# A change to a kernel

A Trainium2 kernel in raw Bass. Each change is traced through the code before it is run; then its result is given, and at the end why.

## The inputs

From the reference program:

~~~python
D_MODEL = 1024
BATCH = 1
SEQ = 256
DEPTH = 2
MEM_LEN = 256
XA_HEADS = 4
XA_HEAD_DIM = D_MODEL // XA_HEADS
D_FF = 256 * ((8 * D_MODEL // 3 + 255) // 256)
BRANCH_W = D_MODEL // 2
S5_GROUP = 16
S5_GROUPS = BRANCH_W // S5_GROUP
S5_STATE = 64
LRU_HEADS = 8
LRU_HEAD_DIM = BRANCH_W // LRU_HEADS
LRU_CONV = 4
LRU_C = 8.0
RW_HEAD_DIM = 64
RW_HEADS = BRANCH_W // RW_HEAD_DIM
RW_DECAY_RANK = 64
RW_A_RANK = 64
RW_GATE_RANK = 128
RW_COLS = 3 * BRANCH_W + RW_DECAY_RANK + RW_A_RANK + RW_GATE_RANK
N_BRANCH = 3
IN_COLS = BRANCH_W + 2 * BRANCH_W + RW_COLS + N_BRANCH * D_MODEL
IN_SPLITS = [BRANCH_W, 2 * BRANCH_W, 3 * BRANCH_W, 3 * BRANCH_W + RW_COLS]
RW_SPLITS = [BRANCH_W, 2 * BRANCH_W, 3 * BRANCH_W, 3 * BRANCH_W + RW_DECAY_RANK,
             3 * BRANCH_W + RW_DECAY_RANK + RW_A_RANK]
ALPHA = (2 * DEPTH) ** 0.25
BETA = (8 * DEPTH) ** -0.25
LN_EPS = 1e-5
RW_GN_EPS = 64e-5
kernel_name = "hybrid_s5_rglru_rwkv7_deepnorm_trunk"
~~~

The reference program's inputs, by name, type and shape:

~~~text
x: float32 [1, 256, 1024]
mem: float32 [1, 256, 1024]
ffn1_wg: float32 [2, 1024, 2816]
ffn1_wu: float32 [2, 1024, 2816]
ffn1_wd: float32 [2, 2816, 1024]
ln1_g: float32 [2, 1024]
ln1_b: float32 [2, 1024]
w_in: float32 [2, 1024, 6400]
s5_lam_re: float32 [2, 32, 64]
s5_lam_im: float32 [2, 32, 64]
s5_log_dt: float32 [2, 32]
s5_b_re: float32 [2, 32, 64, 16]
s5_b_im: float32 [2, 32, 64, 16]
s5_c_re: float32 [2, 32, 16, 64]
s5_c_im: float32 [2, 32, 16, 64]
s5_d: float32 [2, 512]
s5_glu_w1: float32 [2, 512, 1024]
s5_glu_w2: float32 [2, 512, 1024]
lru_conv_w: float32 [2, 4, 512]
lru_conv_b: float32 [2, 512]
lru_wa: float32 [2, 8, 64, 64]
lru_ba: float32 [2, 512]
lru_wx: float32 [2, 8, 64, 64]
lru_bx: float32 [2, 512]
lru_lambda: float32 [2, 512]
lru_w_out: float32 [2, 512, 1024]
rw_mu: float32 [2, 1792]
rw_w0: float32 [2, 512]
rw_w_up: float32 [2, 64, 512]
rw_a0: float32 [2, 512]
rw_a_up: float32 [2, 64, 512]
rw_g_up: float32 [2, 128, 512]
rw_k_k: float32 [2, 512]
rw_k_a: float32 [2, 512]
rw_r_k: float32 [2, 8, 64]
rw_ln_g: float32 [2, 512]
rw_ln_b: float32 [2, 512]
rw_w_out: float32 [2, 512, 1024]
mix_w_out: float32 [2, 1024, 1024]
ln2_g: float32 [2, 1024]
ln2_b: float32 [2, 1024]
xa_wq: float32 [2, 1024, 1024]
xa_wkv: float32 [2, 1024, 2048]
xa_wo: float32 [2, 1024, 1024]
ln3_g: float32 [2, 1024]
ln3_b: float32 [2, 1024]
ffn2_wg: float32 [2, 1024, 2816]
ffn2_wu: float32 [2, 1024, 2816]
ffn2_wd: float32 [2, 2816, 1024]
ln4_g: float32 [2, 1024]
ln4_b: float32 [2, 1024]
~~~

## The kernel

This version passes the check below. Parts that the changes do not touch are left out, as marked.

~~~python
from contextlib import ExitStack
import concourse.bass as bass
import numpy as np
from concourse import mybir
ALU = mybir.AluOpType
ACT = mybir.ActivationFunctionType
AX = mybir.AxisListType
F32 = mybir.dt.float32
F32R = mybir.dt.float32r
P = 128
D = 1024
T = 256
M = 256
# ... lines 14 to 17 left out
ND = D // P
NW = W // P
NT = T // P
H = T // 2
NS = 16
C = 64
# ... lines 24 to 36 left out
EDEC = float(np.exp(-0.5))
MAGIC = 1.5 * 2.0 ** 23
TWO_PI = 2.0 * np.pi
PI_A = 6.28125
PI_B = float(np.float32(TWO_PI - PI_A).view(np.uint32) & np.uint32(0xFFFFF000)) and float(
    np.array([np.float32(TWO_PI - PI_A).view(np.uint32) & np.uint32(0xFFFFF000)], np.uint32).view(np.float32)[0])
PI_C = float(TWO_PI - PI_A - PI_B)
ROWS_A = [("lam_re", NS), ("lam_im", NS), ("log_dt", NS), ("s5_d", NW), ("conv_w", 4 * NW), ("conv_b", NW),
          ("ba", NW), ("bx", NW), ("lam", NW), ("mu", RWT), ("w0", NW), ("a0", NW), ("k_k", NW), ("k_a", NW),
          ("r_k", NW), ("gn_g", NW), ("gn_b", NW)]
# ... lines 47 to 53 stand in the diff
        where[name] = (at, n)
        at += n
    return where, at
CCOL, NCONST = columns(CONST)
PCOL_A, NA = columns(ROWS_A)
PCOL_B, NB = columns(ROWS_B, P)
def constants():
    c = np.zeros((P, NCONST), np.float32)
    def put(name, value):
        a, n = CCOL[name]
        c[:, a:a + n] = value
    p, j = np.arange(P)[:, None], np.arange(P)[None, :]
    i, jc = p % C, np.arange(C)[None, :]
    put("ident", p == j)
    put("heads", p // C == j // C)
    s, t, is_k, is_r = p % C, j % C, p >= C, j >= C
    put("maskG", np.where(is_r, s <= t, is_k & (s < t)))
    put("strictT", i < jc)
    put("off1T", (i // 2 == jc // 2) & (i < jc))
    for b in (1, 2, 4, 8, 16, 32):
# ... lines 74 to 81 stand in the diff
    return c
def ffn_items(i):
    out = []
    for j in range(NF // 2):
# ... lines 86 to 93 left out
def plan():
# ... lines 95 to 97 left out
    mid += [("memT", 0)] + [("k", j) for j in range(4)] + [("v", 0), ("rw", 0), ("rw", 1), ("v", 1)]
# ... lines 99 to 102 left out
BANKS_OF = {"rowsT": 1, "memT": 4, "cT": 2, "bT": 4, "k0": 1, "s5o": 1, "g0": 2, "u0": 2, "g1": 2, "u1": 2, "z": 1, "gate": 1, "w1": 2, "w2": 2,
            "lru": 2, "rw": 2, "k": 1, "v": 1, "q": 1, "attn": 1}
NOT_WEIGHTS = ("attn", "rowsT", "cT", "bT", "k0", "s5o", "memT")
# ... lines 106 to 123 left out
def trunk(nc, io, consts, out):
    with ExitStack() as ctx:
# ... lines 126 to 136 left out
        def sem(name, n=None):
            s = nc.alloc_semaphore(name)
            per_layer[s.name] = n
            return s
        def at(s, n):
            return s, layer[0] * per_layer[s.name] + n
# ... lines 143 to 150 left out
        work, w_at = sb("work", 10240)
# ... lines 152 to 158 left out
        def view(region, at, *dims):
            n = 1
            for d in dims:
                n *= d
            v = region[:, at:at + n]
            if len(dims) == 1:
                return v
            names = "abcd"[:len(dims)]
            return v.rearrange(f"p ({' '.join(names)}) -> p {' '.join(names)}",
                               **{x: d for x, d in zip(names[1:], dims[1:])})
        def const(name):
            a, n = CCOL[name]
            return cst[:, a:a + n]
        def ccol(k):
            a = CCOL["cols"][0]
            return cst[:, a + k:a + k + 1]
        HALF_PI, TINY, GNE, NEG_HALF, LNE, ONE, ZERO = (ccol(k) for k in range(7))
        ident = const("ident")
        def pc(name, k=0, n=1):
            a = (PCOL_A if name in PCOL_A else PCOL_B)[name][0]
            return pcol[:, a + k:a + k + n]
# ... lines 180 to 189 left out
        cosT = view(reg_r, 0, NS, H)
        sinT = view(reg_r, 2048, NS, H)
# ... lines 192 to 198 left out
        memT = [rounded("memT_hi", r_at, 0, ND, M), rounded("memT_lo", r_at, 2048, ND, M)]
# ... lines 200 to 202 left out
        zu2 = view(reg_z, 0, NW, H, 2)
# ... lines 204 to 215 left out
        rot = [view(reg_z, 3072 + 1024 * i, NS // 2, H) for i in range(3)]
# ... lines 217 to 221 left out
        yT = view(reg_z, 1024, NW, T)
        AR = view(work, 0, NW, NC, 2, C)
        gRW = view(work, 2048, NW, T)
        bonus = view(work, 3072, NW, T)
        wk = [view(work, 4096 + 1024 * i, NW, T) for i in range(4)]
        sw, ra = view(work, 1024, NW, T), view(work, 4096, NW, T)
        dec, rk, eN, eC = (view(reg_r, 1024 * i, NW, T) for i in range(4))
        eP = view(work, 5120, NW, T)
        lora_in = view(work, 9216, 2, T)
        xc = h_ = view(work, 4096, NW, T)
        a_, th_, gi_ = (view(work, 6144 + 1024 * i, NW, T) for i in range(3))
        shifted = view(work, 8192, NW, T)
        M_ = X_ = view(work, 5120, NQ, C)
        Usb = view(reg_a, 5120, NW, C)
        S0 = [view(reg_a, 5376 + 256 * i, NW, C) for i in range(2)]
        lnbc, lnbc0 = view(work, 0, 2, D), view(work, 6144, 2, D)
        sil = [view(work, 4096 + 512 * i, 512) for i in range(2)]
        htmp = [view(work, 5120 + 512 * i, 512) for i in range(2)]
        bt_tmp = [view(work, 8192 + 256 * i, NS, 16) for i in range(2)]
# ... lines 241 to 246 stand in the diff
        s5w = view(work, 1024, 2, 2, H)
        s5z = view(work, 1536, 2, 2, H)
        s5n = [[view(work, (2048, 6144)[i] + 1024 * b, 2, 2, 2, H) for b in range(2)] for i in range(2)]
        kk = view(work, 3072, NW, T)
        kk_sq = view(work, 0, NW, T)
        glu = view(work, 9216, NW, T)
# ... lines 253 to 276 left out
        banks = [ctx.enter_context(nc.psum_tensor(f"bank{b}", [P, 512], F32)) for b in range(4)]
        upper = ctx.enter_context(nc.psum_tensor("banks4to7", [P, 2048], F32))
        banks += [upper[:, 512 * b:512 * b + 512] for b in range(4)]
        def bank(b, *dims):
            names = "abcd"[:len(dims)]
            if len(dims) <= 1:
                return banks[b][:, :]
            return banks[b][:, :].rearrange(f"p ({' '.join(names)}) -> p {' '.join(names)}",
                                            **{x: d for x, d in zip(names[1:], dims[1:])})
        def rota(kind, j, b=0):
            return ROTA_AT[((kind, j), b)] % 4
        s_pre = nc.alloc_semaphore("identity_loaded")
        s_prex = [nc.alloc_semaphore(f"x_loaded{t}") for t in range(NT)]
        s_cst = nc.alloc_semaphore("constants_loaded")
        s_preT = nc.alloc_semaphore("prologue_turned")
# ... lines 292 to 386 left out
        s_Ye = sem("rwkv_Y_masked", 10)
# ... lines 388 to 395 left out
        s_Sa = sem("rwkv_Sa", 4)
        s_Sae = sem("rwkv_Sa_evac", 4)
        s_Sn = sem("rwkv_state_product", 3)
# ... lines 399 to 409 stand in the diff
        s_gact = sem("gates_activated", 12)
        s_glu = sem("glu_sigmoid", 4)
        s_m = sem("merged_banks_read", 12)
        s_acc = sem("token_banks_multiplied", 12)
        s_bonr = sem("rwkv_bonus_read", 1)
# ... lines 415 to 431 left out
        def released(item, b):
# ... lines 433 to 445 left out
            if kind == "memT":
# ... lines 447 to 484 left out
        def slot(ring, i, nk, cols):
            return ring[:, i * PIECE:i * PIECE + nk * cols].rearrange("p (k n) -> p k n", k=nk)
# ... lines 487 to 509 left out
            def mark(self, ins, s):
                ins.then_inc(s, 1)
                self.n[s.name] = self.n.get(s.name, 0) + 1
                return self.n[s.name]
            def then(self, ins, s=None):
                s = s or self.chain
                self.eng.wait_ge(s, self.mark(ins, s))
# ... lines 517 to 558 left out
        def _(sp):
# ... lines 560 to 562 left out
            def piece(l, n):
# ... lines 564 to 567 left out
                src, nk, cols = source(l, kind, j, m)
                sp.dma_start(slot(raw, n % RAW, nk, cols), src).then_inc(s_w[n % RAW], 16)
# ... lines 570 to 592 left out
        def _(pe):
# ... lines 594 to 602 left out
            def take(kind, j, m):
# ... lines 604 to 606 left out
                _, nk, cols = source(0, kind, j, m)
# ... lines 608 to 612 left out
            def half_chunk(kind, j, m, src, ready=None):
                if (kind, j) in PLAIN:
                    n = number(kind, j, m)
                    loaded(pe, n)
                    w, o = slot(raw, n % RAW, NW, 256), claim(kind, j, m)
                    for c in range(2):
                        for k in range(NW):
                            last = mm(o[:, c * T:(c + 1) * T], w[:, k, c * P:(c + 1) * P], src[:, k, :],
                                      start=(k == 0), stop=(k == NW - 1))
                elif kind in SQUARE:
                    o, w = claim(kind, j, m), take(kind, j, m)
                    for c in range(2):
                        for k in range(NW):
                            last = mm3(o[:, c * T:(c + 1) * T], [x[:, k, c * P:(c + 1) * P] for x in w],
                                       [x[:, k, :] for x in src], k == 0, k == NW - 1)
                elif kind in WIDE:
                    n, o = number(kind, j, m), claim(kind, j, m)
                    pe.wait_ge(s_hi, SPLIT_AT[n] + 1)
                    hi = slot(ring_hi, SPLIT_AT[n] % SPLIT, ND, P)
                    both = o[:, :].rearrange("p (a t) -> p a t", a=2)
                    for k in range(ND):
                        mm(both, hi[:, k, :], xT_both[:, :, k, :], start=(k == 0), stop=(k == ND - 1), skip_group_check=True)
                    lo = take(kind, j, m)[1]
                    for k in range(ND):
                        last = mm(o[:, 0:T], lo[:, k, :], src[0][:, k, :], start=False, stop=(k == ND - 1),
                                  skip_group_check=True)
                else:
                    if m == 0:
                        claim(kind, j)
                    o = banks[rota(kind, j)]
                    w = take(kind, j, m)
                    for i, k in enumerate(range(ND) if kind == "k" else (4, 5, 0, 1, 6, 7, 2, 3)):
                        if ready is not None and i % 2 == 0:
                            ready(k // 2)
                        last = mm3(o[:, m * T:(m + 1) * T], [x[:, k, :] for x in w], [x[:, k, :] for x in src],
                                   i == 0, i == ND - 1)
                last.then_inc(s_piece, 1)
# ... lines 650 to 698 left out
            def by_channel(kind, j, src, ready=None):
                half_chunk(kind, j, 0, src, ready)
                half_chunk(kind, j, 1, src)
# ... lines 702 to 724 left out
            def ffn(i):
                for kind, j in ffn_items(i):
# ... lines 727 to 742 left out
                            .then_inc(s_rowsT, 1)
                    else:
                        if j == 0 and (i or layer[0]):
# ... lines 746 to 751 stand in the diff
            def last_bank():
                item = max((x for x in ROTA if ROTA_AT[x] % 4 == 0), key=ROTA_AT.get)
                pe.wait_ge(*at(*released(*item)))
# ... lines 755 to 785 left out
            def s5_k0():
                o = claim("k0", 0)
                for t in range(NW):
                    for i in range(2):
                        for q in range(4):
                            c = slice(32 * q, 32 * q + 32)
# ... lines 792 to 807 left out
            for l in range(L):
# ... lines 809 to 818 left out
                def s5_in(t):
# ... lines 820 to 827 left out
                    for i in range(2):
                        for j, w in enumerate((bT1, bT)):
                            for q in range(4):
                                r = slice(32 * q, 32 * q + 32)
                                last = mm(banks[4 + q][:, H * i:H * i + H], view(w, 512 * i, NW, P)[r, t, :],
# ... lines 833 to 916 left out
                pe.wait_ge(*at(s_bonr, 1))
# ... lines 918 to 1020 left out
                for i in range(5):
# ... lines 1022 to 1033 left out
                    half_chunk(kind, j, 0, src)
                    pe.wait_ge(*at(s_Ye, 2 * i + 2))
# ... lines 1036 to 1042 left out
                    half_chunk(kind, j, 1, src)
                pe.wait_ge(*at(s_Va, 5))
                pe.wait_ge(*at(s_Vd, 5))
                for c in range(NC):
                    for h in range(8):
                        t, par = h // 2, h % 2
                        q = t * NC + c
                        r = slice(C * par, C * par + C)
                        last = mm(banks[4 + par][r, t * C:(t + 1) * C], G[:, 2 * q + par, 0:C], SV[:, c, h, :],
                                  start=(t == 0), stop=(c == 0), skip_group_check=True)
                    if c >= 1:
                        pe.wait_ge(*at(s_S, c))
                        for h in range(8):
                            t, par = h // 2, h % 2
                            r = slice(C * par, C * par + C)
# ... lines 1058 to 1060 left out
                    half_chunk("gate", 8 + c, 0, xT)
                    pe.wait_ge(*at(s_Ue, 2 * (c + 1)))
                    for h in range(8):
                        t, par = h // 2, h % 2
                        r = slice(C * par, C * par + C)
# ... lines 1066 to 1068 left out
                    half_chunk("gate", 8 + c, 1, xT)
                    pe.wait_ge(*at(s_Sae, c + 1))
                    if c < NC - 1:
                        for h in range(8):
                            t, par = h // 2, h % 2
                            r = slice(C * par, C * par + C)
# ... lines 1075 to 1079 left out
                    for h in range(8):
                        t, par = h // 2, h % 2
                        q = t * NC + c
                        r = slice(C * par, C * par + C)
# ... lines 1084 to 1086 left out
                    if c >= 1:
                        for h in range(8):
                            t, par = h // 2, h % 2
                            r = slice(C * par, C * par + C)
# ... lines 1091 to 1094 left out
                os = [claim("memT", 0, b) for b in range(4)]
                for b in range(4):
                    for d in (2 * b, 2 * b + 1):
                        for t in range(2):
                            last = nc.tensor.transpose(os[b][:, (d % 2) * M + t * P:(d % 2) * M + (t + 1) * P],
                                                       memtok[:, t, d * P:(d + 1) * P], ident)
# ... lines 1101 to 1108 stand in the diff
                        w = take("v", j, m)
                        for t in range(2):
                            for k in range(ND // 2):
                                last = mm3(o[:, t * 256:(t + 1) * 256],
                                           [x[:, ND // 2 * m + k, t * P:(t + 1) * P] for x in memT],
# ... lines 1114 to 1116 left out
                def first_keys():
# ... lines 1118 to 1120 left out
                    for k in range(ND):
                        if k % 2 == 0:
                            pe.wait_ge(*at(s_memTe, k // 2 + 1))
                        mm(o, hi[:, k, :], memT[0][:, k, :], start=(k == 0), stop=False)
                    lo = take("k", 0, 0)[1]
                    for k in range(ND):
                        mm(o, lo[:, k, :], memT[0][:, k, :], start=False, stop=False)
                    for k in range(ND):
                        if k % 2 == 0:
                            pe.wait_ge(*at(s_memTl, k // 2 + 1))
# ... lines 1131 to 1149 stand in the diff
                memory_values(2)
                ln_turn(1)
                memory_values(3)
# ... lines 1153 to 1208 left out
        def _(act):
            st = Steps(act, c_act)
            def f(o, i, func, **kw):
                return nc.scalar.activation(o, i, func, **kw)
            hi_at = [0]
            def hi_to(kind, j, m=1, ahead=0, l=None, further=True):
                while hi_at[0] <= split_index(kind, j, m, ahead, l, further):
                    i = hi_at[0]
                    if i >= SPLIT:
                        act.wait_ge(s_piece, SPLITS[i - SPLIT] + 1)
                    loaded(act, SPLITS[i])
                    st.mark(f(hi_flat(i), raw_flat(SPLITS[i]), ACT.Copy), s_hi)
                    hi_at[0] += 1
            def normalise(n, t):
                if t == 1:
# ... lines 1224 to 1226 left out
                    st.mark(f(x, x, ACT.Copy, scale=rstd[1]), s_lnxa)
                    return
                act.wait_ge(*at(s_lnb, n + 1))
                st.mark(f(xtok[:, 0, :], xtok[:, 0, :], ACT.Identity, scale=rstd[0], bias=nbias[0]), s_lnxa)
            def ln(n, third=None):
                def affine(o, b, each=None):
                    for d in (2 * b, 2 * b + 1):
                        ins = f(o[:, d, :], bank(4 + b, 2, T)[:, d % 2, :], ACT.Identity, scale=pc(f"ln{n}_g", d),
                                bias=pc(f"ln{n}_b", d))
# ... lines 1236 to 1257 left out
            def rotation(q, *piece):
                act.wait_ge(*at(s_rot, 4 * q + 1))
                sl = slice(8 * q, 8 * q + 8)
# ... lines 1261 to 1273 left out
            for b in range(2):
                act.wait_ge(s_preT, 3 + b)
                f(xT[0][:, 2 * b:2 * b + 2, :], bank(4 + b, 2, T), ACT.Copy).then_inc(s_preA, 1)
# ... lines 1277 to 1279 left out
            for l in range(L):
# ... lines 1281 to 1314 left out
                def ln_weights(n):
                    if n == 1:
                        act.wait_ge(*at(s_yrw, 1))
# ... lines 1318 to 1351 left out
                for g in range(2):
                    act.wait_ge(*at(s_lora, g + 1))
                    for t in range(NW):
                        st.mark(f((sw, ra)[g][:, t, :], bank(4 + 2 * g + t // 2, 2, T)[:, t % 2, :], ACT.Sigmoid,
                                  bias=pc("a0" if g else "w0", t)), s_lora_a)
# ... lines 1357 to 1396 left out
                for b in range(2):
                    st.mark(f(BKtok[:, 4 * b:4 * b + 4, :], bank(4 + b, 4, P), ACT.Copy), s_toke)
                hi_to("w1", 1, 0, further=False)
                act.wait_ge(*at(s_tok, 2))
                for b in range(2):
                    st.mark(f(SV[C:P, :, 2 * b:2 * b + 2, :], bank(4 + b, 4, 2, C)[C:P], ACT.Copy), s_toke)
                glu_sigmoid(0, ("w1", 1, 1))
                hi_to("w2", 1, 0, further=False)
                for g in range(2):
                    act.wait_ge(*at(s_lg, g + 1))
                    for t in range(NW):
                        st.mark(f((a_, gi_)[g][:, t, :], bank(4 + 2 * g + t // 2, 2, T)[:, t % 2, :], ACT.Sigmoid,
                                  bias=pc("bx" if g else "ba", t)), s_lga)
                act.wait_ge(*at(s_lga, 4))
                for t in range(NW):
                    st.mark(f(th_[:, t, :], a_[:, t, :], ACT.Tanh, scale=sp8[:, t:t + 1]), s_lth)
                act.wait_ge(*at(s_lth, 4))
                for t in range(NW):
                    st.mark(f(a_[:, t, :], a_[:, t, :], ACT.Exp, scale=sp8n[:, t:t + 1]), s_lga)
                hi_to("w2", 1, 1, further=False)
                act.wait_ge(*at(s_lq, 1))
                st.mark(f(th_, th_, ACT.Sqrt), s_lm)
# ... lines 1419 to 1423 left out
                for i in range(5):
                    hi_to(*fill[i])
                    if i == 4:
                        act.wait_ge(*at(s_V, 9))
                        st.mark(f(X_[:, 1::2, :], bank(7, 8, C), ACT.Copy), s_Va)
                        break
                    act.wait_ge(*at(s_W, 2 * i + 1))
                    st.mark(f(W_[:, 1::2, :], bank(7, 8, C), ACT.Copy), s_Wa)
                    act.wait_ge(*at(s_V, 2 * i + 2))
                    st.mark(f(V_[:, 1], bank(5, 8, C), ACT.Copy), s_Va)
                    if i == 2:
                        act.wait_ge(*at(s_yl, NW))
                        st.mark(f(ly_r[0], ly, ACT.Copy), s_ylh)
# ... lines 1437 to 1440 left out
                for c in range(NC):
                    hi_to("gate", 8 + c)
                    act.wait_ge(*at(s_Sa, c + 1))
                    for par in range(2):
                        ins = f(SV[0:C, c, par::2, :], bank(6 + par, 2, NW, C)[0:C, 1], ACT.Copy)
# ... lines 1446 to 1452 left out
                    for par in range(2):
                        r = slice(C * par, C * par + C)
                        st.mark(f(yT[r, :, C * c:C * c + C], bank(5 - par, 2, NW, C)[r, 1], ACT.Copy), s_ye)
                for b in range(4):
# ... lines 1457 to 1459 left out
                    st.mark(f(memT[0][:, 2 * b:2 * b + 2, :], bank(rota("memT", 0, b), 2, M), ACT.Copy), s_memTe)
                def k_evac(j):
                    done_chunk(act, "k", j)
                    st.mark(f(kmT[:, 2 * j:2 * j + 2, :], bank(rota("k", j), 2, M), ACT.Copy), s_kv)
                def v_evac(j):
                    done_chunk(act, "v", j)
                    st.mark(f(vm[:, :, 256 * j:256 * j + 256], bank(rota("v", j), 2, 256), ACT.Copy), s_kv)
# ... lines 1467 to 1486 stand in the diff
                hi_to("rw", 1)
                hi_to("v", 1, 0)
                merged_hi(0)
# ... lines 1490 to 1507 left out
                def softmax_exp(h):
                    act.wait_ge(*at(s_mx, h + 1))
                    for t in range(NT):
                        k = NT * h + t
                        ins = f(attn_p[:, h, t, :], banks[rota("attn", h)][:, t * M:(t + 1) * M], ACT.Exp, bias=nmax[:, k:k + 1],
                                scale=1.0 / 16.0, accum_out=rsum[:, k:k + 1])
                    st.mark(ins, s_ex2)
                def q_evac(j):
                    done_chunk(act, "q", j)
                    st.mark(f(qT[:, 2 * j:2 * j + 2, :], bank(rota("q", j), 2, T), ACT.Copy), s_q)
                def p_evac(h):
                    act.wait_ge(*at(s_pT, h + 1))
                    st.mark(f(attn_pT[:, h, :, :], bank(rota("attn", h), 2, T), ACT.Copy), s_pTe)
                def o_hi(h):
                    act.wait_ge(*at(s_o, h + 1))
                    st.mark(f(oT[0][:, 2 * h:2 * h + 2, :], bank(rota("attn", h), 2, T), ACT.Copy), s_oh)
# ... lines 1524 to 1569 left out
        def _(dve):
            st = Steps(dve, c_dve)
            v = nc.vector
            tt, ts, stt = v.tensor_tensor, v.tensor_scalar, v.scalar_tensor_tensor
            lo_at = [0]
            def lo_to(kind, j, m=1, ahead=0, l=None, further=True):
                while lo_at[0] <= split_index(kind, j, m, ahead, l, further):
                    i = lo_at[0]
                    if LO_AT[SPLITS[i]][0] == "dve":
                        dve.wait_ge(s_hi, i + 1)
                        n = SPLITS[i]
                        st.mark(tt(lo_flat(n), raw_flat(n), hi_flat(i), ALU.subtract), s_lo["dve"])
                    lo_at[0] += 1
            def ln(n, kind, j, scale, after, within=(), between=(), halfway=()):
# ... lines 1584 to 1627 left out
                for i, b in enumerate((2, 3, 0, 1)):
                    sl = slice(2 * b, 2 * b + 2)
# ... lines 1630 to 1681 left out
            for b in (2, 3, 0, 1):
# ... lines 1683 to 1686 left out
                sl = slice(2 * b, 2 * b + 2)
                tt(xT[1][:, sl, :], bank(4 + b, 2, T), xT[0][:, sl, :], ALU.subtract).then_inc(s_preX, 1)
            def prep():
# ... lines 1690 to 1693 left out
                lam = pc("lam", 0, NW)
                st.then(stt(alam, lam, -1.0, lam, ALU.mult, ALU.max), s_p1)
            def angle_reduced():
                lre, lim = pc("lam_re", 0, NS), pc("lam_im", 0, NS)
# ... lines 1698 to 1700 left out
                st.then(ts(rnd, ang, 1.0 / TWO_PI, MAGIC, ALU.mult, ALU.add))
                st.then(ts(rnd, rnd, MAGIC, None, ALU.subtract))
            def angle_parts():
                for part in (PI_A, PI_B, PI_C):
                    st.then(stt(ang, rnd, -part, ang, ALU.mult, ALU.add))
                st.then(stt(aab, ang, -1.0, ang, ALU.mult, ALU.max), s_p1)
                st.then(ts(phi, ang, 2.0 / TWO_PI, None, ALU.mult))
            def softplus_argument():
                dve.wait_ge(*at(s_p2, 2))
                st.then(ts(w_, u_, 2.0, None, ALU.add))
                st.then(v.reciprocal(w_, w_))
                st.then(tt(w_, w_, u_, ALU.mult))
                st.then(tt(w2_, w_, w_, ALU.mult))
                st.then(ts(pl, w2_, 1.0 / 19.0, None, ALU.mult))
            def softplus_series(first, end):
                for k in range(first, end, -2):
                    st.then(stt(pl, pl, 1.0 / k, w2_, ALU.add, ALU.mult))
            def softplus_result():
                lam = pc("lam", 0, NW)
                st.then(stt(pl, pl, 1.0, w_, ALU.add, ALU.mult))
                st.then(ts(u_, lam, -1.0, 0.0, ALU.mult, ALU.max))
                st.then(stt(pl, pl, 2.0, u_, ALU.mult, ALU.add))
                v.tensor_scalar(sp8, pl, 8.0, None, ALU.mult)
                v.tensor_scalar(sp8n, pl, -8.0, None, ALU.mult)
                st.then(ts(omka, pc("k_a", 0, NW), -1.0, 1.0, ALU.mult, ALU.add))
            def pole_less_one():
                dve.wait_ge(*at(s_p2, 6))
                st.then(stt(em, rho, 1.0, th, ALU.add, ALU.mult))
                st.then(tt(t1, s1, s1, ALU.mult))
                st.then(ts(t2, t1, -2.0, 1.0, ALU.mult, ALU.add))
                st.then(tt(t2, em, t2, ALU.mult))
                st.then(stt(nre, t1, -2.0, t2, ALU.mult, ALU.add))
            def pole_imaginary():
                st.then(stt(t1, s1, 2.0, c1, ALU.mult, ALU.mult))
                st.then(tt(nim, rho, t1, ALU.mult))
                st.then(ts(lbr, nre, 1.0, None, ALU.add))
                st.then(tt(rho2, rho, rho, ALU.mult))
            def pole_norm():
                lre, lim = pc("lam_re", 0, NS), pc("lam_im", 0, NS)
# ... lines 1740 to 1742 left out
                st.then(v.reciprocal(den, den))
            def factor_real():
                lre, lim = pc("lam_re", 0, NS), pc("lam_im", 0, NS)
# ... lines 1746 to 1749 left out
            def factor_imaginary():
                lre, lim = pc("lam_re", 0, NS), pc("lam_im", 0, NS)
                st.then(tt(t1, nim, lre, ALU.mult))
                st.then(tt(t2, nre, lim, ALU.mult))
                st.then(tt(t1, t1, t2, ALU.subtract))
                st.then(tt(fi, t1, den, ALU.mult))
            def factor_next():
                st.then(tt(t1, fr, lbr, ALU.mult))
                st.then(tt(t2, fi, nim, ALU.mult))
                st.then(tt(fr1, t1, t2, ALU.subtract))
                st.then(tt(t1, fr, nim, ALU.mult))
                st.then(tt(t2, fi, lbr, ALU.mult))
# ... lines 1762 to 1768 stand in the diff
            def turns_size():
                st.then(stt(rot[1], rot[0], -1.0, rot[0], ALU.mult, ALU.max), s_rot)
            def rotation_square(q):
                sl = slice(8 * q, 8 * q + 8)
                dve.wait_ge(*at(s_rots, 2 * q + 2))
                st.then(stt(rot[2], sinT[:, sl, :], -2.0, sinT[:, sl, :], ALU.mult, ALU.mult))
            def rotation_sine(q):
                sl = slice(8 * q, 8 * q + 8)
                st.then(stt(sinT[:, sl, :], sinT[:, sl, :], 2.0, cosT[:, sl, :], ALU.mult, ALU.mult), s_rot)
            def rotation_cosine(q):
                st.then(ts(cosT[:, 8 * q:8 * q + 8, :], rot[2], 1.0, None, ALU.add), s_rot)
            def ffn1_step(j):
# ... lines 1781 to 1796 left out
                if j in (4, 7):
                    st.then(ts(rot[1], rot[0], MAGIC, None, ALU.add))
# ... lines 1799 to 1805 left out
                if j in (4, 7):
                    st.then(ts(rot[1], rot[1], MAGIC, None, ALU.subtract))
# ... lines 1808 to 1840 left out
            for l in range(L):
# ... lines 1842 to 1846 left out
                def s5_half(t, b, piece):
                    sl = slice(4 * t + b, 4 * t + b + 3, 2)
# ... lines 1849 to 1918 left out
                    ins = v.tensor_tensor_scan(dec[:, t, :], const("reset"), sw[:, t, :], 0.0, ALU.mult, ALU.add)
# ... lines 1920 to 1966 left out
                def merge(k):
                    j, b = (k % 4) // 2, k % 2
                    sl = slice(2 * (k % 4), 2 * (k % 4) + 2)
# ... lines 1970 to 2012 left out
                st.then(stt(th_, h_, 1.0, th_, ALU.add, ALU.mult), s_lq)
# ... lines 2014 to 2018 left out
                def masked(name, par):
                    m = const(name)[C * par:C * par + C]
                    return upper[C * par:C * par + C, 1024 - 1024 * par:2048 - 1024 * par]\
                        .rearrange("p (q c) -> p q c", q=NQ), m.unsqueeze(1).to_broadcast([C, NQ, C])
                eye = const("eye2").unsqueeze(1).to_broadcast([P, NQ, C])
                dve.wait_ge(*at(s_N, 1))
                for par in range(2):
                    st.mark(tt(V_[:, par], bank(4 + par, 8, C),
                               const("off1T").unsqueeze(1).to_broadcast([P, NQ // 2, C]), ALU.mult), s_Nb)
# ... lines 2028 to 2048 left out
                for i in range(5):
                    m = const(f"off{2 << i}").unsqueeze(1).to_broadcast([P, NQ // 2, C])
                    if i == 4:
                        merge(4)
                    for par in range(2):
                        dve.wait_ge(*at(s_Y, 2 * i + par + 1))
                        st.mark(tt(Y_[:, par], bank(4 + par, 8, C), m, ALU.mult), s_Ye)
# ... lines 2056 to 2069 left out
                    if i == 2:
                        dve.wait_ge(*at(s_ylh, 1))
                        st.mark(tt(ly_r[1], ly, ly_r[0], ALU.subtract), s_yll)
                    lo_to(*fill[i + 1], 0, further=False)
                for c in range(NC):
                    dve.wait_ge(*at(s_U, c + 1))
                    for par in range(2):
                        r = slice(C * par, C * par + C)
# ... lines 2078 to 2081 left out
                    if c < NC - 1:
                        lo_to("gate", 9 + c, 0, further=False)
                        dve.wait_ge(*at(s_Sn, c + 1))
                        pcb = pC[:, :, c:c + 1].to_broadcast([P, NW, C])
                        src, new = bank(7, 2, NW, C)[:, 0], S0[(c + 1) % 2]
                        if c:
                            st.then(tt(new, src, S0[c % 2], ALU.add))
                            st.then(tt(new, new, pcb, ALU.mult), s_S)
# ... lines 2090 to 2096 stand in the diff
                    st.mark(tt(memT[1][:, sl, :], bank(rota("memT", 0, b), 2, M), memT[0][:, sl, :], ALU.subtract),
                            s_memTl)
                for b in range(4):
                    if b == 1:
# ... lines 2101 to 2132 stand in the diff
                lo_to("v", 1, 0, further=False)
                merged_lo(0)
                merged_lo(1)
# ... lines 2136 to 2145 left out
                def score_max(h):
                    dve.wait_ge(*at(s_sc, h + 1))
                    k = slice(NT * h, NT * h + NT)
                    st.then(v.tensor_reduce(nmax[:, k], bank(rota("attn", h), NT, M), AX.X, ALU.max))
                    st.then(ts(nmax[:, k], nmax[:, k], -1.0 / 16.0, None, ALU.mult), s_mx)
                def normalise(h):
                    dve.wait_ge(*at(s_ex2, h + 1))
                    k = slice(NT * h, NT * h + NT)
                    st.then(v.reciprocal(rinv[:, k], rsum[:, k]))
                    for t in range(NT):
                        ins = ts(attn_p[:, h, t, :], attn_p[:, h, t, :], rinv[:, NT * h + t:NT * h + t + 1], None,
                                 ALU.mult)
                    st.then(ins, s_pn)
                def o_evac(h):
                    dve.wait_ge(*at(s_o, h + 1))
                    dve.wait_ge(*at(s_oh, h + 1))
                    sl = slice(2 * h, 2 * h + 2)
                    st.mark(tt(oT[1][:, sl, :], bank(rota("attn", h), 2, T), oT[0][:, sl, :], ALU.subtract), s_oe)
# ... lines 2164 to 2193 left out
            st.then(stt(xtok[:, 1, :], xtok[:, 1, :], mv[1][:, 0:1], lnbc[:, 0, :], ALU.subtract, ALU.mult))
            dve.wait_ge(*at(s_lnr, NT * 3 + NT))
            for t, c0, n in LAST_PARTS[1:]:
                x = xtok[:, t, c0:c0 + n]
                stt(x, x, rstd[1], lnbc[:, 1, c0:c0 + n], ALU.mult, ALU.add).then_inc(s_last, 1)
        @block.gpsimd
        def _(pool):
# ... lines 2201 to 2227 left out
            def piece_lo(kind, j, l, m):
# ... lines 2229 to 2231 left out
                st.then(tt(lo_flat(n), raw_flat(n), hi_flat(i), ALU.subtract), s_lo["pool"])
            def hidden_lo(i, j):
# ... lines 2234 to 2236 left out
                st.mark(tt(lo, htmp[j % 2], hi, ALU.subtract), s_hl)
            piece_lo("g0", 0, 0, 0)
            for l in range(L):
# ... lines 2240 to 2243 left out
                g.tensor_copy(prow[r0:r0 + NS, 0, :].rearrange("s (g q) -> s g q", g=2),
                              dt_raw[r0:r0 + NS, :].unsqueeze(2).to_broadcast([NS, 2, 64])).then_inc(s_dtx, 1)
# ... lines 2246 to 2249 left out
                half_s, half_c = const("half_state"), const("half_chan")
                for i in range(2):
                    for h in range(2):
                        ins = tt(c_bd[i][:, :, 64 * h:64 * h + 64], c_raw[i],
                                 half_c[:, h:h + 1].unsqueeze(2).to_broadcast([P, NW, C]), ALU.mult)
# ... lines 2255 to 2257 left out
                frb, fib, fr1b, fi1b = (x.unsqueeze(2).to_broadcast([P, NS, 16]) for x in (fr, fi, fr1, fi1))
                for i in range(4):
# ... lines 2260 to 2262 left out
                    st.then(tt(bt_tmp[0], bt_tmp[0], bt_tmp[1], ALU.add if i % 2 else ALU.subtract))
                    for h in range(2):
                        dst = b_bd[i].rearrange("p t (s h c) -> p (t s) h c", s=4, h=2)[:, :, h, :]
                        ins = tt(dst, bt_tmp[0], half_s[:, h:h + 1].unsqueeze(2).to_broadcast([P, NS, 16]), ALU.mult)
# ... lines 2267 to 2269 left out
                lr, li = (x.unsqueeze(2).to_broadcast([P, NS, 32]) for x in (lbr, nim))
# ... lines 2271 to 2279 left out
                st.then(tt(o_im, c_tmp[0], c_tmp[1], ALU.subtract), s_c1)
                hidden_lo(0, 10)
                ln(0, ("z", ZORD[0], l))
                pool.wait_ge(*at(s_bce, 6))
                pool.wait_ge(*at(s_rot, 8))
                st.then(g.memset(zrw[:, :, 0:1], 0.0), s_zz)
# ... lines 2286 to 2291 stand in the diff
                    hidden_lo(1, j)
                ln(3, ("g0", 0, l + 1) if l + 1 < L else None)
N_PAR_DMA = len(ROWS_A) + len(ROWS_B)
# ... lines 2295 to 2299 left out
def kernel(**inputs):
# ... lines 2301 to 2304 left out
    for name in _INS:
        a = np.ascontiguousarray(inputs[name])
# ... lines 2307 to 2315 left out
~~~

## The check

Each version is built for the chip and then run in the instruction-level simulator with its race detector on. The run must end, and the outputs must be finite and agree with the reference within bounds. A version can fail by a data race, a semaphore race, a deadlock, NaN or inf, wrong values, a read of memory that it has not written, or a refusal by the build. The simulator fills memory that was never written with NaN and refuses most reads of bytes that still belong to an earlier tile.

## Change 1, to the kernel above

~~~diff
--- before.py
+++ after.py
@@ -47,7 +47,8 @@
 ROWS_B = [(f"ln{n}_{x}", ND) for n in range(4) for x in "gb"]
 CONST = [("ident", P), ("heads", P), ("maskG", P), ("strictT", C), ("off1T", C)] + \
         [(f"off{b}", C) for b in (1, 2, 4, 8, 16, 32)] + \
-        [("eye2", C), ("time", T), ("reset", T), ("half_state", 2), ("half_chan", 2), ("cols", 8)]
+        [("eye2", C), ("time", H), ("reset", T), ("half_state", 2), ("half_chan", 2), ("cols", 8),
+         ("pick", 32), ("spread", P), ("centre", P)]
 def columns(rows, start=0):
     at, where = start, {}
     for name, n in rows:
@@ -74,8 +75,11 @@
         put(f"off{b}", (i // (2 * b) == jc // (2 * b)) & (i % (2 * b) >= b) & (jc % (2 * b) < b)
             | (i == jc) & (b > 1))
     put("eye2", i == jc)
-    put("time", np.arange(T)[None, :])
+    put("time", np.arange(H)[None, :])
     put("reset", np.arange(T)[None, :] % C != 0)
+    put("pick", p // C == np.arange(32)[None, :])
+    put("spread", p % 32 == j // C)
+    put("centre", (p == j) - (p // C == j // C) / C)
     put("half_state", p // C == np.arange(2)[None, :])
     put("half_chan", (p // 16) % 2 == np.arange(2)[None, :])
     put("cols", np.array([np.pi / 2, 1e-12, GN_EPS, -0.5, LN_EPS / ALPHA ** 2, 1.0, 0.0, 0.0], np.float32)[None, :])
@@ -241,6 +245,7 @@
         c_tmp = [view(work, 8704 + 512 * i, NS, 32) for i in range(2)]
         xf = view(work, 6144, ND, T)
         qT = view(work, 4096, ND, T)
+        std = view(work, 6144, T)
         yrw_r = [rounded("rwkv_y_hi", w_at, 6144, NW, T), rounded("rwkv_y_lo", w_at, 4096, NW, T)]
         merged_r = [rounded("merged_hi", w_at, 5120, ND, T), rounded("merged_lo", w_at, 7168, ND, T)]
         s5m = view(work, 0, 2, 2, 2, H)
@@ -399,11 +404,13 @@
         s_S = sem("rwkv_state", 3)
         s_y = sem("rwkv_y", 4)
         s_ye = sem("rwkv_y_evac", 8)
-        s_mean = sem("rwkv_mean", 1)
-        s_yc = sem("rwkv_centred", 1)
-        s_ysq = sem("rwkv_centred_squared", 1)
+        s_yc = sem("rwkv_centred", 2)
+        s_ysq = sem("rwkv_centred_squared", 2)
         s_var = sem("rwkv_variance", 1)
         s_gnr = sem("rwkv_std", 1)
+        s_gnrr = sem("rwkv_inverse_std", 1)
+        s_gnb = sem("rwkv_inverse_std_spread", 1)
+        s_gb = sem("rwkv_gate_and_bonus_scaled", 9)
         s_yrw = sem("rwkv_gated", 1)
         s_yrwh = sem("rwkv_gated_hi", 1)
         s_yrwl = sem("rwkv_gated_lo", 1)
@@ -746,6 +753,15 @@
                             pe.wait_ge(*at(s_lny, 3 * NT * i))
                         pe.wait_ge(*at(s_hl, i * (NF // 2) + j + 1))
                         by_token(kind, j, hT, j == 0, j == NF // 2 - 1)
+            def head_sums(o, x):
+                for t in range(NW):
+                    last = mm(o[32 * t:32 * t + 32, 0:T], const("pick"), x[:, t, :], start=True, stop=True)
+                return last
+            def spread_heads(b, x):
+                for t in range(NW):
+                    r = slice(32 * t, 32 * t + 32)
+                    last = mm(bank(b + t // 2, 2, T)[:, t % 2, :], const("spread")[r, :], x[r, :], start=True, stop=True)
+                return last
             def keep_clocked(o, count):
                 for _ in range(count):
                     nc.tensor.transpose(o[:, 0:P], ident, ident)
@@ -1101,8 +1117,8 @@
                     last.then_inc(s_memT, 1)
                 pe.wait_ge(*at(s_ye, 2 * NC))
                 for h in range(2):
-                    last = mm(banks[4 + h][:, :], const("heads"), yT[:, 2 * h:2 * h + 2, :], start=True, stop=True)
-                last.then_inc(s_mean, 1)
+                    mm(banks[4 + h][:, :], const("centre"), yT[:, 2 * h:2 * h + 2, :], start=True, stop=True)\
+                        .then_inc(s_yc, 1)
                 def memory_values(j):
                     o = claim("v", j)
                     for m in range(2):
@@ -1131,19 +1147,20 @@
                         last = mm(o, hi[:, k, :], memT[1][:, k, :], start=False, stop=(k == ND - 1))
                     last.then_inc(s_piece, 1)
                 first_keys()
+                pe.wait_ge(*at(s_ysq, 2))
+                head_sums(banks[6], wk[1]).then_inc(s_var, 1)
                 half_chunk("k", 0, 1, memT)
-                pe.wait_ge(*at(s_ysq, 1))
-                for h in range(2):
-                    last = mm(banks[6 + h][:, :], const("heads"), wk[1][:, 2 * h:2 * h + 2, :], start=True, stop=True)
-                last.then_inc(s_var, 1)
-                for j in range(1, 4):
+                half_chunk("k", 1, 0, memT)
+                pe.wait_ge(*at(s_gnrr, 1))
+                spread_heads(6, std).then_inc(s_gnb, 1)
+                half_chunk("k", 1, 1, memT)
+                for j in range(2, 4):
                     by_channel("k", j, memT)
                 memory_values(0)
                 pe.wait_ge(*at(s_yrwl, 1))
                 by_channel("rw", 0, yrw_r)
                 by_channel("rw", 1, yrw_r)
                 memory_values(1)
-                pe.wait_ge(*at(s_gnr, 1))
                 for j in range(4):
                     pe.wait_ge(*at(s_ml, j + 1))
                     by_token("mix", j, merged_r, j == 0, j == 3)
@@ -1467,20 +1484,21 @@
                 def merged_hi(j):
                     act.wait_ge(*at(s_m, 8 + j + 1))
                     st.mark(f(merged_r[0][:, 2 * j:2 * j + 2, :], merged[:, 2 * j:2 * j + 2, :], ACT.Copy), s_mh)
-                act.wait_ge(*at(s_yc, 1))
-                st.mark(f(wk[1], wk[0], ACT.Square), s_ysq)
-                hi_to("k", 1)
+                for h in range(2):
+                    act.wait_ge(*at(s_yc, h + 1))
+                    st.mark(f(wk[1][:, 2 * h:2 * h + 2, :], bank(4 + h, 2, T), ACT.Square), s_ysq)
+                hi_to("k", 1, further=False)
                 act.wait_ge(*at(s_var, 1))
-                for h in range(2):
-                    ins = f(wk[2][:, 2 * h:2 * h + 2, :], bank(6 + h, 2, T), ACT.Sqrt, bias=GNE, scale=1.0 / C)
-                st.mark(ins, s_gnr)
+                st.mark(f(std, banks[6][:, 0:T], ACT.Sqrt, bias=GNE, scale=1.0 / C), s_gnr)
+                hi_to("k", 2, 0, further=False)
                 k_evac(0)
                 for j in range(1, 4):
                     hi_to("k", j, ahead=1)
                     k_evac(j)
+                    if j == 1:
+                        act.wait_ge(*at(s_yrw, 1))
+                        st.mark(f(yrw_r[0], wk[0], ACT.Copy), s_yrwh)
                 hi_to("v", 0)
-                act.wait_ge(*at(s_yrw, 1))
-                st.mark(f(yrw_r[0], wk[0], ACT.Copy), s_yrwh)
                 hi_to("rw", 0, further=False)
                 v_evac(0)
                 ln_weights(1)
@@ -1762,7 +1780,7 @@
                 st.then(tt(fi1, t1, t2, ALU.add), s_p1)
             def turns_product(q):
                 sl = slice(8 * q, 8 * q + 8)
-                time = const("time")[:, 0:H].unsqueeze(1).to_broadcast([P, 8, H])
+                time = const("time").unsqueeze(1).to_broadcast([P, 8, H])
                 st.then(tt(rot[0], time, phi[:, sl].unsqueeze(2).to_broadcast([P, 8, H]), ALU.mult))
             def turns_fraction():
                 st.then(tt(rot[0], rot[0], rot[1], ALU.subtract), s_rot)
@@ -2090,7 +2108,7 @@
                         else:
                             st.then(tt(new, src, pcb, ALU.mult), s_S)
                     stream_scaled(0, c)
-                yc, sd = wk[0], wk[2]
+                yc = wk[0]
                 def mem_lo(b):
                     dve.wait_ge(*at(s_memTe, b + 1))
                     sl = slice(2 * b, 2 * b + 2)
@@ -2101,32 +2119,31 @@
                         lo_to("k", 0, 0)
                     mem_lo(b)
                 lo_to("k", 0)
-                dve.wait_ge(*at(s_mean, 1))
+                dve.wait_ge(*at(s_gb, 9))
                 for h in range(2):
-                    ins = stt(yc[:, 2 * h:2 * h + 2, :], bank(4 + h, 2, T), -1.0 / C, yT[:, 2 * h:2 * h + 2, :],
-                              ALU.mult, ALU.add)
-                st.then(ins, s_yc)
-                lo_to("k", 1)
+                    sl = slice(2 * h, 2 * h + 2)
+                    dve.wait_ge(*at(s_yc, h + 1))
+                    ins = tt(yc[:, sl, :], bank(4 + h, 2, T), gRW[:, sl, :], ALU.mult)
+                st.then(ins)
+                lo_to("k", 1, further=False)
                 dve.wait_ge(*at(s_gnr, 1))
+                st.then(v.reciprocal(std, std), s_gnrr)
+                lo_to("k", 2, 0, further=False)
+                dve.wait_ge(*at(s_gnb, 1))
                 for h in range(2):
-                    st.then(v.reciprocal(sd[:, 2 * h:2 * h + 2, :], sd[:, 2 * h:2 * h + 2, :]))
-                    lo_to("k", 2, h)
-                st.then(tt(yc, yc, sd, ALU.mult))
-                for t in range(NW):
-                    ins = ts(yc[:, t, :], yc[:, t, :], pc("gn_g", t), pc("gn_b", t), ALU.mult, ALU.add)
-                    if t == 1:
-                        lo_to("k", 3, 0)
+                    sl = slice(2 * h, 2 * h + 2)
+                    ins = tt(yc[:, sl, :], yc[:, sl, :], bank(6 + h, 2, T), ALU.mult)
                 st.then(ins)
-                st.then(tt(yc, yc, bonus, ALU.add))
-                lo_to("v", 0, 0)
-                st.then(tt(yc, yc, gRW, ALU.mult), s_yrw)
+                lo_to("k", 2, further=False)
+                st.then(tt(yc, yc, bonus, ALU.add), s_yrw)
+                lo_to("k", 3, 0, further=False)
+                dve.wait_ge(*at(s_yrwh, 1))
+                st.mark(tt(yrw_r[1], yc, yrw_r[0], ALU.subtract), s_yrwl)
+                lo_to("k", 3)
                 def merged_lo(j):
                     dve.wait_ge(*at(s_mh, j + 1))
                     sl = slice(2 * j, 2 * j + 2)
                     st.mark(tt(merged_r[1][:, sl, :], merged[:, sl, :], merged_r[0][:, sl, :], ALU.subtract), s_ml)
-                lo_to("v", 0, further=False)
-                dve.wait_ge(*at(s_yrwh, 1))
-                st.mark(tt(yrw_r[1], wk[0], yrw_r[0], ALU.subtract), s_yrwl)
                 lo_to("rw", 1, further=False)
                 merge(8)
                 merge(9)
@@ -2286,6 +2303,14 @@
                 st.then(g.memset(lx[:, :, 0:3], 0.0), s_zz)
                 pool.wait_ge(*at(s_nrm, 1))
                 st.then(tt(kkn, kkn, NEG_HALF.to_broadcast([P, 2 * NT * NW]), ALU.pow), s_nrr)
+                pool.wait_ge(*at(s_bonr, 1))
+                pool.wait_ge(*at(s_Ye, 4))
+                for t in range(NW):
+                    st.mark(g.tensor_scalar(bonus[:, t, :], bonus[:, t, :], pc("gn_b", t), None, ALU.add), s_gb)
+                pool.wait_ge(*at(s_gb, 4))
+                st.then(tt(bonus, bonus, gRW, ALU.mult), s_gb)
+                for t in range(NW):
+                    st.mark(g.tensor_scalar(gRW[:, t, :], gRW[:, t, :], pc("gn_g", t), None, ALU.mult), s_gb)
                 ln(1)
                 ln(2, ("g1", 0, l))
                 for j in range(NF // 2):
~~~

### Trace

1. The hunks in order.
- CONST: `time` shrinks from 256 to 128 columns; `pick` (32), `spread` (128) and `centre` (128) are added.
- `constants()`: fills the three new entries and the shorter `time`.
- Views: `std = view(work, 6144, T)`.
- Semaphores: `s_mean` goes; `s_yc` and `s_ysq` become 2 per layer; `s_gnrr` 1, `s_gnb` 1 and `s_gb` 9 are new.
- PE helpers: `head_sums` and `spread_heads`.
- PE: centring in banks 4 and 5, sums in bank 6, spread in banks 6 and 7; the wait on `s_gnr` goes.
- ACT: Square straight from banks 4 and 5, Sqrt into `std`, earlier `yrw_r[0]`.
- DVE: `turns_product` index, product with `gRW`, reciprocal of `std`, product with banks 6 and 7, bonus sum, earlier `yrw_r[1]`.
- Pool: nine marked instructions that fold `gn_b`, `gn_g` and the gate into `bonus` and `gRW`.

2. Constants. The growth is -128 + 32 + 128 + 128 = 160 columns, 640 bytes a partition, which is small. `turns_product` drops `[:, 0:H]`, and the new `time` has exactly H = 128 columns, so `[P, 8, H]` still matches. Any other reader of `time` would be in left-out lines.

3. Centring. `centre[p, j] = (p == j) - (p // C == j // C) / C` is symmetric, so `centre.T @ yT` gives y minus its 64-channel mean. The moving operand has 2 * 256 = 512 columns, one bank. Both matmuls increment `s_yc`, giving 1 then 2, equal to the declared 2. `pe.wait_ge(*at(s_ye, 2 * NC))` still stands ahead of them. The values are right.

4. `head_sums`. For t = 0 the output is `banks[6][0:32, 0:256]`, for t = 3 it is `[96:128, 0:256]`. The stationary operand is `[128, 32]`. `start=True` clears one bank × quadrant, and each t has its own quadrant. Rows 32t and 32t+1 hold the two head sums; `pick` is zero in columns 2 to 31, so the other 30 rows hold 0. Is all of `std` finite? Sqrt takes `GNE` as bias, so the zero rows give sqrt(eps) and the reciprocal is finite. ACT reads all 128 partitions, all written. This closes.

5. `spread_heads(6, std)`. The values: row tile t has `spread[p, j]` true for p % 32 == j // 64, so row 32t feeds channels 0 to 63 and row 32t+1 feeds 64 to 127. Correct in arithmetic. The placement by hand:
- t = 0: operands start at partition 0, output bank 6, columns 0:256, partitions 0:128.
- t = 1: operands start at partition 32, output bank 6, columns 256:512, partitions 0:128.
- t = 2: start 64, bank 7, columns 0:256.
- t = 3: start 96, bank 7, columns 256:512.
K is 32, so the row tile follows the start partition. Do two row tiles write one bank at once? Yes for t = 0 with 1 and t = 2 with 3: they are issued back to back with no wait. The Trainium skill (PSUM page, bank collisions) says different row tiles cannot access one bank at the same time and that software must synchronise them; the measured case is an error, or wrong sums with narrow outputs. Does matmul order help? The TensorE page says matmuls of different row groups run concurrently, starting about 4 ns apart, while ending in program order. The overlap is therefore the normal case. `s5_in` contrasts: its four row slices `r = slice(32 * q, ...)` go to `banks[4 + q]`, one bank each. This suspicion does not close; it is a PSUM bank conflict.

6. Readers of banks 4 and 5. ACT: `act.wait_ge(*at(s_yc, h + 1))`, then Square reads `bank(4 + h, 2, T)`. DVE: `dve.wait_ge(*at(s_gb, 9))`, `dve.wait_ge(*at(s_yc, h + 1))`, then `tt(yc[:, sl, :], bank(4 + h, 2, T), gRW[:, sl, :], ALU.mult)`. Does anything order the two reads? `s_gb` comes from Pool, whose printed waits are on `s_bonr` and `s_Ye`, neither a completion of Square. DVE does not wait on `s_ysq` before the product, and ACT's Square does not wait on the product. Both may read bank 4 from s_yc = 1, over the same quadrants. The same PSUM page counts a ScalarE read against a VectorE read of one bank × quadrant as a collision. The old code read these banks on DVE alone. A second conflict, possible by timing; whether the detector counts two reads cannot be told from the printed lines.

7. `std` storage. It covers work 6144:6400, the start of old `wk[2]`, which was written at the same stage. ACT writes it, DVE inverts it after `s_gnr`, PE reads it after `s_gnrr`. `yrw_r[0]` starts at 6144 as well, but ACT writes that after `s_yrw`, which DVE raises after `s_gnb`, so PE has finished. Banks 6 and 7: ACT's Sqrt read precedes `s_gnrr`, hence the spread write. Ordered.

8. Removed `s_gnr` wait before `mix`. PE waits on `s_ml` there, and DVE issues `merged_lo` after its own reads of banks 4 to 7. PE has already waited on `s_yrwl`, which is past the reads through `s_yrw`; ACT's Square is covered by `s_ysq` before `head_sums`. Closed.

9. Pool fold. Four adds give `s_gb` 4, the product 5, four scales 9; the per-layer stride is 9. Formula: yc · rstd · (gn_g · gate) + (bonus + gn_b) · gate equals the old result. All operands are SBUF, legal for Pool. `tt(bonus, bonus, gRW)` waits for 4 adds, and `st.then` holds the gRW rescale until the product is complete. The last writers of `bonus` and `gRW` are in left-out lines, so the cover by `s_bonr` and `s_Ye` ≥ 4 is not fully shown.

10. Progress. PE waits for `s_ysq` 2 before k0's second half; ACT first squares, needing only `s_yc`. `hi_to("k", 1, further=False)` then stands before `s_var`, and its ring wait depends on SPLIT and `split_index`, both left out. DVE's `lo_to("k", 2, further=False)` before `s_yrw` needs splits that ACT makes through `hi_to("k", 1, ahead=1)`; this too rests on left-out lines. No cycle is shown.

11. `yrw_r[1]` lies on 4096:5120, the bytes of `yc`; the subtract is in place with equal shape, after `s_yrwh`, so ACT has read `wk[0]`. Fine.

12. Weighing. Arithmetic, counts and storage hold. The row-tile conflict in `spread_heads` comes on every schedule that overlaps row groups; the ACT/DVE double read of banks 4 and 5 comes earlier in program order but depends on timing. Both are PSUM bank conflicts. The forecast is a failure of that class, with doubt about how far the simulator models either one and about the hidden ring sizes.

Verdict before the run: it fails with a data race (chance of passing: 40 in 100).

### Result

The version failed with a data race.

~~~text
PsumBankConflict: PSUM bank conflict (core 0): DVE READ(banks4to7) and the earlier Activation READ(banks4to7) both use PSUM bank 4, partitions 0-31, and nothing orders them: the earlier instruction is Activation instruction #318 and engine DVE is only synchronized with Activation instructions through #317.
Prior Instruction I-14301 : ACT Activation wait:S[rwkv_centred]>=1 out=[dt.float32@work_57_set+5120:[[10240, 128], [1, 512]]] in=[dt.float32@banks4to7_set:[[2048, 128], [1, 512]], 0, 1, 0] func=ActivationFunctionType.Square  update:S[rwkv_centred_squared]++1
Current Instruction I-17035 : DVE TensorTensor wait:S[rwkv_centred]>=1 out=[dt.float32@work_57_set+4096:[[10240, 128], [1, 512]]] in=[dt.float32@banks4to7_set:[[2048, 128], [1, 512]], dt.float32@work_57_set+2048:[[10240, 128], [1, 512]]] op=AluOpType.mult 
~~~

## Trying a fix

Step 6 found this: Activation #318, the Square, and DVE's product with `gRW` both read bank 4, while DVE knows Activation only through #317. DVE must wait on `s_ysq`. Step 5's row tiles sharing banks 6 and 7 need separate banks; 4 and 5 are free after `s_gnrr`.

~~~diff
--- before.py
+++ after.py
@@ -761,5 +761,5 @@
                 for t in range(NW):
                     r = slice(32 * t, 32 * t + 32)
-                    last = mm(bank(b + t // 2, 2, T)[:, t % 2, :], const("spread")[r, :], x[r, :], start=True, stop=True)
+                    last = mm(banks[b + t][:, 0:T], const("spread")[r, :], x[r, :], start=True, stop=True)
                 return last
             def keep_clocked(o, count):
@@ -1153,5 +1153,5 @@
                 half_chunk("k", 1, 0, memT)
                 pe.wait_ge(*at(s_gnrr, 1))
-                spread_heads(6, std).then_inc(s_gnb, 1)
+                spread_heads(4, std).then_inc(s_gnb, 1)
                 half_chunk("k", 1, 1, memT)
                 for j in range(2, 4):
@@ -2124,4 +2124,5 @@
                     sl = slice(2 * h, 2 * h + 2)
                     dve.wait_ge(*at(s_yc, h + 1))
+                    dve.wait_ge(*at(s_ysq, h + 1))
                     ins = tt(yc[:, sl, :], bank(4 + h, 2, T), gRW[:, sl, :], ALU.mult)
                 st.then(ins)
@@ -2131,7 +2132,6 @@
                 lo_to("k", 2, 0, further=False)
                 dve.wait_ge(*at(s_gnb, 1))
-                for h in range(2):
-                    sl = slice(2 * h, 2 * h + 2)
-                    ins = tt(yc[:, sl, :], yc[:, sl, :], bank(6 + h, 2, T), ALU.mult)
+                for t in range(NW):
+                    ins = tt(yc[:, t, :], yc[:, t, :], banks[4 + t][:, 0:T], ALU.mult)
                 st.then(ins)
                 lo_to("k", 2, further=False)
~~~

The wait on `s_ysq` at `h + 1` puts each DVE read after the Square of that bank, and Square needs only `s_yc`, so no cycle arises. The four spread products now have a bank each, written after `s_ysq` 2 and `s_gnrr` have covered the readers of banks 4 and 5. All counts stay. The remaining risk is likely in the left-out split rings, where the moved `hi_to` and `lo_to` calls could stall, or in the last users of `gRW`. Chance of passing: 77 in 100.

The patched version passed the check.

The run confirms that the patched version passes, though it was not run on a chip. The wait on `s_ysq` cures the read pair; it gives up the overlap of Square and the DVE product on one bank, and the `s_yc` wait before it is now redundant. The move of the spread to banks 4 to 7 cures a hazard that no message named; no run tested that hunk alone. "Likely in the left-out split rings" was a guess, and no stall came.

## Why change 1 failed

The deciding rule comes from the message and from the Trainium skill's PSUM page: two engines on one bank × quadrant need an order, even when both only read. Before the change, DVE alone read `bank(4 + h, 2, T)` at this stage, and ACT squared `wk[0]` in SBUF.

A chip would be harmed whenever the reads overlap. The page records read against read as `PSUM_COLLISION` on 20 of 20 executes, mostly with wrong data. This kernel on a chip: not run.

The trace in hindsight. The forecast was right. Step 6 decided it: it named the ACT and DVE reads of bank 4 and the missing order. The result settles its doubt about the detector, which does count two reads.

Step 5's row-tile conflict in `spread_heads` was not the reported one. The run stopped at the read pair, so whether the checker flags the conflict was not shown; on the PSUM page it is a real hazard. The patched version lacks it: `mm(banks[b + t][:, 0:T]`, called with b = 4, gives each row tile its own bank.

Steps 2, 9 and 10 left doubts on left-out lines (readers of `time`, last writers of `bonus` and `gRW`, ring sizes). The patched version keeps those parts and passes, in the simulator only.

To carry over. When a change brings a second engine to a PSUM bank × quadrant, to read or to write, check that one access is ordered after the other's completion, for instance by a wait on its semaphore or through a chain of waits. Two waits on the producer alone leave two reads unordered. Check also that row tiles of one tiling mode that may run at the same time do not write one bank × quadrant.
